# A change to a kernel

A Trainium2 kernel in Tile. Each change is traced through the code before it is run; then its result is given, and at the end why.

## The inputs

From the reference program:

~~~python
D_MODEL = 1024
BATCH = 1
SEQ = 2048
DEPTH = 2
HEAD_DIM = 64
GRID_W = 64
NQ_A = 4
NKV_A = 2
NQ_B = 4
NKV_B = 2
NH_C = 4
NQ_D = 4
NKV_D = 2
DIFF_DIM = HEAD_DIM // 2
BRANCH_W = 4 * HEAD_DIM
D_MIX = 4 * BRANCH_W
D_IN = (2 * NQ_A + 2 * NKV_A) * HEAD_DIM + (2 * NQ_B + 2 * NKV_B) * HEAD_DIM + 4 * NH_C * HEAD_DIM + (2 * NQ_D + 2 * NKV_D) * 2 * DIFF_DIM
Q_BLOCK = 128
WINDOW = 128
NA_KH = 8
NA_KW = 16
ROPE_THETA = 10000.0
EPS = 1e-6
NEG_INF = -1e30
kernel_name = "hybrid_parallel_heads_encoder"
_drawn_inputs = setup_inputs
def setup_inputs(seed: int = 0) -> dict:
    key = jax.random.key(seed)
    ks = jax.random.split(key, 14)
    f32 = jnp.float32
    nrm = lambda k, shp: jax.random.normal(k, shp, dtype=f32)
    return {
        "x": nrm(ks[0], (BATCH, SEQ, D_MODEL)),
        "norm_g": 1.0 + 0.02 * nrm(ks[1], (DEPTH, D_MODEL)),
        "w_in": nrm(ks[2], (DEPTH, D_MODEL, D_IN)) * D_MODEL ** -0.5,
        "w_out": nrm(ks[3], (DEPTH, D_MIX, D_MODEL)) * D_MIX ** -0.5,
        "qn_a": 1.0 + 0.02 * nrm(ks[4], (DEPTH, HEAD_DIM)),
        "kn_a": 1.0 + 0.02 * nrm(ks[5], (DEPTH, HEAD_DIM)),
        "sink_b": 0.5 * nrm(ks[6], (DEPTH, NQ_B)),
        "rpb_c": 0.1 * nrm(ks[7], (DEPTH, NH_C, 2 * NA_KH - 1, 2 * NA_KW - 1)),
        "lam_q1": 0.1 * nrm(ks[8], (DEPTH, DIFF_DIM)),
        "lam_k1": 0.1 * nrm(ks[9], (DEPTH, DIFF_DIM)),
        "lam_q2": 0.1 * nrm(ks[10], (DEPTH, DIFF_DIM)),
        "lam_k2": 0.1 * nrm(ks[11], (DEPTH, DIFF_DIM)),
        "subln_d": 1.0 + 0.02 * nrm(ks[12], (DEPTH, 2 * DIFF_DIM)),
        "final_g": 1.0 + 0.02 * nrm(ks[13], (D_MODEL,)),
    }
def setup_inputs(seed=0):
    import zlib
    import numpy as np
    out = dict(_drawn_inputs(seed))
    spreads = {}
    factors = {'norm_g': 4.137,
     'qn_a': 8.0,
     'kn_a': 8.0,
     'sink_b': 8.0,
     'rpb_c': 8.0,
     'lam_k1': 4.473,
     'subln_d': 8.0,
     'final_g': 2.742}
    for name, (base, spread) in spreads.items():
        noise = np.random.default_rng([zlib.crc32(name.encode()), seed]).standard_normal(out[name].shape)
        drawn = base * np.exp(spread * noise) if base else spread * noise
        out[name] = __import__('jax').numpy.asarray(drawn.astype(out[name].dtype))
    for name, factor in factors.items():
        out[name] = (out[name] * factor).astype(out[name].dtype)
    return out
~~~

## The kernel

This version passes the check below. Parts that the changes do not touch are left out, as marked.

~~~python
import math
from itertools import cycle
from contextlib import ExitStack
import numpy as np
import concourse.bass as bass
import concourse.tile as tile
from concourse import mybir
from concourse._compat import with_exitstack
from concourse.masks import make_identity
F32 = mybir.dt.float32
F32R = mybir.dt.float32r
ACTF = mybir.ActivationFunctionType
ALU = mybir.AluOpType
AX = mybir.AxisListType
PSUM = bass.MemoryType.PSUM
DRAM = bass.MemoryType.DRAM
S = 2048
# ... lines 18 to 23 left out
GAP2 = 2
GAP3 = 0
KQ = 5
EVB = 3
EVC = 3
MS0 = 2
WPT = 13
WOU = 360
KA0 = 16
FR2 = 12.2
# ... lines 34 to 45 left out
def rope_table():
# ... lines 47 to 54 left out
    cc, sc = cs(t % 64, 32)
    cb, sb = cs(t, 64)
# ... lines 57 to 63 left out
def trunk_kernel(ctx, tc, x, norm_g, w_in, w_out, qn_a, kn_a, sink_b, rpb_c, lam_q1, lam_k1, lam_q2, lam_k2,
                 subln_d, final_g, rope, bmask, out, depth=DEPTH):
    nc = tc.nc
    V, A, G, PE = nc.vector, nc.scalar, nc.gpsimd, nc.tensor
    const = ctx.enter_context(tc.tile_pool(name="const", bufs=1, reuse_waits="tile"))
    lay = ctx.enter_context(tc.tile_pool(name="lay", bufs=1, reuse_waits="tile"))
    big = ctx.enter_context(tc.tile_pool(name="big", bufs=10, reuse_waits="tile"))
    big2 = ctx.enter_context(tc.tile_pool(name="big2", bufs=2, reuse_waits="tile"))
    dr = ctx.enter_context(tc.tile_pool(name="dr", bufs=1, space=DRAM))
    idr = const.tile([128, 128], F32R, name="idr")
    with tc.tile_pool(name="idp", bufs=1) as idp:
# ... lines 75 to 159 left out
    def out_proj(l, mx_d, mid=None):
        last = l == depth - 1
        with tc.tile_pool(name="ost", bufs=2, reuse_waits="tile") as ost, tc.tile_pool(name="xp", bufs=2, reuse_waits="tile") as xp, \
                tc.tile_pool(name="os", bufs=4, reuse_waits="tile") as osm, tc.tile_pool(name="ms", bufs=2, reuse_waits="tile") as msp, \
                tc.tile_pool(name="yps", bufs=4, space=PSUM, reuse_waits="tile") as yps:
# ... lines 165 to 215 left out
    wo_tiles, ms_first = [], []
# ... lines 217 to 225 left out
    for l in range(depth):
# ... lines 227 to 258 left out
        ks_d = {(g, b): dr.tile([128, 4, 256 if g == "C" else 128], F32, name=f"ks{g}{l}_{b}") for g in "ABC" for b in range(4)}
# ... lines 260 to 265 left out
        def load_w(wp, st, k, c0, w, act=False, s=None, wt=None):
            if s is None:
                s = st.tile([128, w], F32, tag="st", name="wst")
            nc.sync.dma_start(out=s, in_=w_in[l, k * 128:(k + 1) * 128, c0:c0 + w])
            if wt is None:
                wt = wp.tile([128, 2, w], F32R, tag="w", name="wt")
# ... lines 272 to 278 left out
        def in_proj_k(z, h, wk, k):
            kc = slice(k * 128, (k + 1) * 128)
            PE.matmul(z, lhsT=h[:, 0, kc], rhs=wk[:, 0, :], start=(k == 0), stop=False)
            yield
            PE.matmul(z, lhsT=h[:, 0, kc], rhs=wk[:, 1, :], start=False, stop=False)
            yield
            PE.matmul(z, lhsT=h[:, 1, kc], rhs=wk[:, 0, :], start=False, stop=(k == KD - 1))
# ... lines 286 to 307 left out
        dvx = ExitStack()
        dv = dvx.enter_context(tc.tile_pool(name="dv", bufs=2, reuse_waits="tile"))
        with tc.tile_pool(name="wd", bufs=16, reuse_waits="tile") as wp, tc.tile_pool(name="st", bufs=3, reuse_waits="tile") as st:
            ws = []
            def load_wd():
                stage = []
                if l == 0:
                    for _ in range(2):
                        b = big.tile([128, 5, 384], F32, tag="b", name="wst0")
                        stage += [b[:, i, :] for i in range(5)]
                for c in range(2):
                    ws.append([load_w(wp, st, k, OFF_D + 384 * c, 384, l == 0 and k % 2 == 0, stage.pop(0) if stage else None)
# ... lines 320 to 322 left out
            p1 = ExitStack()
            xtp = p1.enter_context(tc.tile_pool(name="xt", bufs=2, reuse_waits="tile"))
            xh = p1.enter_context(tc.tile_pool(name="xh", bufs=2, reuse_waits="tile"))
            zp = p1.enter_context(tc.tile_pool(name="zd", bufs=2, reuse_waits="tile"))
            zps = p1.enter_context(tc.tile_pool(name="zps", bufs=4, space=PSUM, reuse_waits="tile"))
            tps = p1.enter_context(tc.tile_pool(name="tps", bufs=4, space=PSUM, reuse_waits="tile"))
            vd = big.tile([128, NT, 128], F32, tag="b", name="vd")
            for c in range(2):
                kd0.append(big2.tile([128, S], F32R, tag="b", name="kd0"))
            def x_tile(t):
                xt = xtp.tile([128, D], F32R if l else F32, tag="x", name="xt")
                nc.sync.dma_start(out=xt.bitcast(F32) if l else xt, in_=xres[t])
                h = make_ht(l, t, xt, big if t < HALF else xh, tps, zp)
# ... lines 336 to 345 left out
            def d_post(t, z1, z2):
                rs = rstd[l][:, t:t + 1]
                zq = zp.tile([128, 384], F32, tag="zq", name="zq")
                A.activation(zq, z1, ACTF.Copy, scale=rs)
                zg = zp.tile([128, 256], F32, tag="zg", name="zg")
                V.tensor_scalar(vd[:, t, :], z2[:, 0:128], rs, 0.0, op0=ALU.mult, op1=ALU.add)
                A.activation(zg, z2[:, 128:384], ACTF.Copy, scale=rs)
                gs = zp.tile([128, 2, 128], F32, tag="gs", name="gs")
                gate(zp, zg, gs.rearrange("p a b -> p (a b)"))
# ... lines 355 to 357 left out
                cos, sin = load_rope(zp, t, 256, 32)
                r1, r2 = rope_parts(zp, zq.rearrange("p (h w) -> p h w", h=12), 12, 32, 1, cos, sin)
                qk = zp.tile([128, 12, 32], F32, tag="qk", name="qk")
                G.tensor_tensor(qk, r1, r2, op=ALU.add)
                sp = zp.tile([128, 4, 4, 32], F32R, tag="sp", name="sp")
# ... lines 363 to 367 left out
            def d_stack(t, qk, sp):
                ts = slice(t * 128, (t + 1) * 128)
                p = tps.tile([128, 512], F32, tag="t", name="qT")
                for i in range(2):
                    PE.transpose(p[:, i * 128:(i + 1) * 128], qk[:, 4 * i:4 * i + 4, :].rearrange("p a b -> p (a b)"), idn)
                qt = zp.tile([128, 2, 2, 128], F32R, tag="qt", name="qt")
# ... lines 374 to 379 left out
                p = tps.tile([128, 512], F32, tag="t", name="kT")
# ... lines 381 to 384 left out
                k1 = zp.tile([128, 256], F32R, tag="k1", name="k1")
# ... lines 386 to 389 left out
            for t in range(NT):
                h = hs.pop(t)
                if t == WPT:
                    wb = big.tile([128, 4, 2, 256], F32R, tag="b", name="wb")
                    for k in range(4):
                        s = st.tile([128, 384], F32, tag="st", name="wst")
                        wpre.append(load_w(wp, st, k, OFF_A, 256, True, s[:, 0:256], wb[:, k]))
# ... lines 397 to 399 left out
                for c in range(2):
                    z = zps.tile([128, 384], F32, tag="z", name="z")
                    for k in range(KD):
                        for _ in in_proj_k(z, h, ws[c][k], k):
                            pass
                    zs.append(z)
                cur = d_post(t, *zs)
                if prev is not None:
# ... lines 408 to 410 left out
            p1.close()
        with tc.tile_pool(name="sm", bufs=6, reuse_waits="tile") as sm, \
                tc.tile_pool(name="ov", bufs=2, reuse_waits="tile") as ov, tc.tile_pool(name="pp", bufs=2, reuse_waits="tile") as pp, \
                tc.tile_pool(name="sps", bufs=3, space=PSUM, reuse_waits="tile") as sps, tc.tile_pool(name="ops", bufs=1, space=PSUM, reuse_waits="tile") as ops, \
                tc.tile_pool(name="tps2", bufs=2, space=PSUM, reuse_waits="tile") as tps:
            later = []
            ev = [0]
            vt, kt = {}, {}
            tpool = cycle([tps])
            def evac(dst, src, mode):
                ev[0] += 1
                if mode and ev[0] % mode == 0:
# ... lines 423 to 433 left out
            def flush():
                while later:
                    later.pop(0)[1]()
            def dense_scores(q_list, k_ap, scale, nscale, zacc, p):
                mx = sm.tile([128, 4], F32, tag="mx", name="mx")
                for j in range(4):
                    s = sps.tile([128, 512], F32, tag="s", name="S")
                    c = j * 512
                    for i, q in enumerate(q_list):
                        PE.matmul(s, lhsT=q, rhs=k_ap[:, c:c + 512], start=(i == 0), stop=(i == len(q_list) - 1))
                    V.tensor_scalar(p[:, c:c + 512], s, 1.0, None, op0=ALU.mult, op1=ALU.max, accum_out=mx[:, j:j + 1])
                    tick()
                    if j < 3:
                        yield
                nm = sm.tile([128, 1], F32, tag="nm", name="nm")
                jk = sm.tile([128, 4], F32, tag="jk", name="jk")
                V.tensor_scalar(jk, mx, nscale, None, op0=ALU.mult, op1=ALU.min, accum_out=nm)
                A.activation(p, p, ACTF.Exp, bias=nm, scale=scale, accum_out=zacc)
            def dense_front(u, i):
                p, c = u["p"], slice(i * 256, (i + 1) * 256)
                tp = next(tpool).tile([128, 512], F32, tag="t", name="PTp")
                for h in range(2):
                    for a in range(2):
                        j = i * 2 + a
                        PE.transpose(tp[:, (h * 2 + a) * 128:(h * 2 + a + 1) * 128], p[:, h, j * 128:(j + 1) * 128], idn)
                evac(p[:, :, c], tp.rearrange("p (h k) -> p h k", h=2), u["ev"])
            def dense_back(u):
                js = range(NT) if u["fixed"] else range(NT - 1, -1, -1)
                for n, j in enumerate(js):
                    a = j % 2
                    PE.matmul(u["o"][a * 64:(a + 1) * 64, 0:256], lhsT=u["v"](0, j), rhs=u["p"][:, :, j * 128:(j + 1) * 128],
                              start=(n < 2), stop=(n >= NT - 2))
            def small_front(u, i):
# ... lines 467 to 473 stand in the diff
                        PE.transpose(tp[0:kw, (a * 2 + h) * 128:(a * 2 + h + 1) * 128], ws[h][:, j * kw:(j + 1) * kw], idn)
                w = len(js) * 256
                evac(u["pt"][0:kw, i * 512:i * 512 + w], tp[0:kw, 0:w], u["ev"])
            def small_back(u):
                n, kw = u["n"], u.get("kw", 128)
                for j in range(n):
                    for h in range(2):
                        PE.matmul(u["o"][h * 64:(h + 1) * 64, u["oc"]:u["oc"] + 128], lhsT=u["v"](h, j),
                                  rhs=u["pt"][0:kw, (j * 2 + h) * 128:(j * 2 + h + 1) * 128], start=(j == 0), stop=(j == n - 1))
# ... lines 483 to 486 left out
            def finish2(gg, os, t, fb, o, fp=None, cm=None):
                tp = o if fp is None else fp()[:, 0:128]
                PE.transpose(tp, gg.rearrange("p a b -> p (a b)"), idn)
                if cm is None:
                    m = ov.tile([128, 128], F32, tag="m", name="mix")
                    V.tensor_tensor(m, tp, os, op=ALU.mult)
                    nc.sync.dma_start(out=mx_d[t][:, fb, :], in_=m)
                else:
                    rg, ch = divmod(t, 2)
                    if ch == 0:
                        cm[fb] = cm["pool"].tile([128, 4, 2, 32], F32, tag=f"mc{fb}", name="mixc")
                    m = cm[fb]
                    V.tensor_tensor(m[:, :, ch, :], tp.rearrange("p (r c) -> p r c", r=4), os.rearrange("p (r c) -> p r c", r=4), op=ALU.mult)
                    if ch == 1:
                        for k in range(2):
                            nc.sync.dma_start(out=mx_d[2 * rg + k][:, fb, :], in_=m[:, 2 * k:2 * k + 2, :, :].rearrange("p r x c -> p (r x c)"))
            def take_o(u):
                os = ov.tile([128, 128], F32, tag="os", name="os", bufs=4)
                o = u["o"]
                if u["par"]:
# ... lines 507 to 510 left out
                else:
                    A.copy(os, o[:, u["oc"]:u["oc"] + 128])
                return os
            def fin_plain(u):
                os = take_o(u)
                gg = finish(u["g"], u["rz"])
                for _ in range(u["fd"]):
                    yield
                finish2(gg, os, u["t"], u["fb"], u["o"][:, 256 + u["oc"]:384 + u["oc"]], None, u.get("cm"))
            def fin_d(u):
# ... lines 521 to 528 stand in the diff
                s2 = sm.tile([128, 2], F32, tag="s2", name="s2")
                V.tensor_tensor(s2, tp[:, 0:2], rz2, op=ALU.mult)
                V.tensor_tensor(s2, s2, rz2, op=ALU.mult)
# ... lines 532 to 540 stand in the diff
                V.reciprocal(rz, zt)
                V.tensor_scalar(rz, rz, 0.5, 0.0, op0=ALU.mult, op1=ALU.add)
                return rz
            def load_gate(g, t, i):
                gt = ov.tile([128, 128], F32, tag="gt", name="gt", bufs=7)
                if g == "C":
                    rg, ch = divmod(t, 2)
                    src = bass.AP(tensor=gc_d.tensor, offset=gc_d.offset + (256 * rg + 32 * ch) * 256 + i * 128,
                                  ap=[[16384, 4], [256, 32], [1, 128]])
                    nc.sync.dma_start(out=gt, in_=src)
                else:
                    nc.sync.dma_start(out=gt, in_=(gd_d[t] if g == "D" else gs_d[g, t])[:, i, :])
                return gt
# ... lines 554 to 561 stand in the diff
                for g in groups:
                    ends.append((ends[-1] if ends else 0) + sum(u["ns"] for u in g))
                def s_all():
                    for g in groups:
                        for u in g:
                            for _ in u["s"](u):
                                cnt[0] += 1
                                yield
                sg = s_all()
                fa = 0.0
                def fillers(n):
                    nonlocal fa
# ... lines 574 to 576 left out
                    adv(fill, k)
# ... lines 578 to 581 left out
                def slot(target):
                    fin_all()
                    n = max(0, math.ceil(target - 1e-6) - cnt[0])
                    for _ in range(n):
                        next(sg, None)
                        fillers(f_rate / n)
                    if n == 0:
                        fillers(f_rate)
                while cnt[0] < ends[0]:
                    next(sg)
# ... lines 592 to 597 stand in the diff
                    while cnt[0] < ends[k]:
                        next(sg)
                    flush()
# ... lines 601 to 609 stand in the diff
                    flush()
                    for u in g:
                        u["get_o"](u)
                    for u in g:
                        u["back"](u)
                    for u in g:
                        fins.append(u["fin"](u))
                while fins:
                    fin_all()
                    fillers(f_rate)
            def own_o(u):
                u["o"] = ops.tile([128, 512], F32, tag="o", name="O")
            def d_scores(u):
                kv, t = u["kv"], u["t"]
                q = u["qp"].tile([128, 4, 128], F32R, tag="qd", name="qd")
                for c in range(2):
                    nc.sync.dma_start(out=q[c * 64:(c + 1) * 64, :, :].bitcast(F32).rearrange("p m q -> p (m q)"),
                                      in_=qd_d[t][kv].rearrange("a d m q -> (a d) (m q)"))
                u["g"] = load_gate("D", t, kv)
                u["p"] = pp.tile([128, 2, S], F32, tag="p", name="P")
                u["rz"] = sm.tile([128, 2], F32, tag="rz2", name="rz2")
                for g in range(2):
                    zt = sm.tile([128, 2], F32, tag="zt", name="zt")
                    p1 = u["p1"].tile([128, S], F32, tag="p1", name="P1")
                    for c in range(2):
                        yield from dense_scores([q[:, g * 2 + c, :]], u["k"](c), SC32, -SC32, zt[:, c:c + 1], p1 if c else u["p"][:, g, :])
                        if c == 0:
                            yield
                    def comb(p0=u["p"][:, g, :], p1=p1, zt=zt, g=g):
                        rz = sm.tile([128, 2], F32, tag="rz", name="rz")
                        V.reciprocal(rz, zt)
                        V.tensor_copy(u["rz"][:, g:g + 1], rz[:, 0:1])
                        cf = sm.tile([128, 1], F32, tag="cf", name="cf")
                        V.scalar_tensor_tensor(cf, zt[:, 0:1], nlam, rz[:, 1:2], op0=ALU.mult, op1=ALU.mult)
# ... lines 644 to 651 stand in the diff
                    ss = sm.tile([128, H], F32, tag="ss6", name="ss6")
                    V.tensor_reduce(ss, sq, axis=AX.X, op=ALU.add)
                    return rsqrt(sm, ss, H, 1.0 / 64, "a")
                def rope_ab(grp, t, z3):
                    if grp == "A":
                        cos, sin = load_rope(zp, t, 0, 64)
                        return rope_parts(zp, z3, z3.shape[1], 64, 2, cos, sin)
                    cos, sin = load_rope(zp, t, 128, 64)
                    return rope_parts(zp, z3, z3.shape[1], 64, 1, cos, sin)
                def q_chunk(grp, t, z):
                    rs = rstd[l][:, t:t + 1]
                    zq = zp.tile([128, 256], F32, tag="zq", name="zq")
# ... lines 664 to 670 left out
                    qs = zp.tile([128, 4, 64], F32, tag="qs", name="qs", bufs=3)
# ... lines 672 to 674 left out
                def q_store(grp, t, qs):
                    p = zps.tile([128, 256], F32, tag="z", name="qT")
                    for i in range(2):
                        PE.transpose(p[:, i * 128:(i + 1) * 128], qs[:, i * 128:(i + 1) * 128], idn)
                    qt = zp.tile([128, 2, 2, 128], F32R, tag="qt", name="qt")
# ... lines 680 to 685 left out
                def kv_chunk(grp, t, z):
                    rs = rstd[l][:, t:t + 1]
                    zq = zp.tile([128, 256], F32, tag="zq", name="zkv")
                    A.activation(zq, z, ACTF.Copy, scale=rs)
                    nc.sync.dma_start(out=vs_d[grp][:, t, :], in_=zq[:, 128:256])
                    ks = zp.tile([128, 2, 64], F32, tag="ks", name="ks")
# ... lines 692 to 699 left out
                def g_chunk(grp, t, z):
                    rs = rstd[l][:, t:t + 1]
                    zg = zp.tile([128, 256], F32, tag="zq", name="zg")
                    A.activation(zg, z, ACTF.Copy, scale=rs)
                    gs = zp.tile([128, 2, 128], F32, tag="gs", name="gs")
                    gate(zp, zg, gs.rearrange("p a b -> p (a b)"))
                    nc.sync.dma_start(out=gc_d[t * 128:(t + 1) * 128, :].rearrange("p (a b) -> p a b", a=2) if grp == "C" else gs_d[grp, t],
                                      in_=gs)
                def cq_chunk(grp, t, z):
                    rs = rstd[l][:, t:t + 1]
                    qs = zp.tile([128, 4, 64], F32, tag="qs", name="qs", bufs=3)
# ... lines 711 to 713 left out
                def qc_store(t, qs):
                    p = zps.tile([128, 256], F32, tag="z", name="qT")
                    for i in range(2):
                        PE.transpose(p[:, i * 128:(i + 1) * 128], qs[:, i * 128:(i + 1) * 128], idn)
                    if t % 2 == 0:
                        qcp[0] = zp.tile([128, 2, 2, 2, 4, 32], F32R, tag="qc", name="qc", bufs=1)
                    r0 = (t % 2) * 2
                    qt = qcp[0]
                    for x in range(2):
                        px = p.rearrange("p (k r x c) -> p x k r c", k=2, r=2, x=2)[:, x]
                        hi, lo = qt[:, x, :, 0, r0:r0 + 2, :], qt[:, x, :, 1, r0:r0 + 2, :]
                        A.copy(hi, px)
                        V.tensor_tensor(lo, px, hi.bitcast(F32), op=ALU.subtract)
# ... lines 727 to 730 left out
                def ck_chunk(grp, t, z):
                    zv = zp.tile([128, 256], F32, tag="zq", name="zv")
                    A.activation(zv, z, ACTF.Copy, scale=rstd[l][:, t:t + 1])
                    nc.sync.dma_start(out=ks_d["C", t // 4][:, t % 4, :], in_=zv)
                def cv_chunk(grp, t, z):
                    zv = zp.tile([128, 256], F32, tag="zq", name="zv")
# ... lines 737 to 741 left out
                for g, off in (("A", OFF_A), ("B", OFF_B)):
                    ab += [(g, off, q_chunk), (g, off + 256, kv_chunk), (g, off + 512, g_chunk)]
                cc = [("C", OFF_C, cq_chunk), ("C", OFF_C + 256, ck_chunk), ("C", OFF_C + 512, cv_chunk), ("C", OFF_C + 768, g_chunk)]
                order = [ab[0], cc[1], ab[1], cc[2], ab[3], cc[0], ab[4], ab[2], ab[5], cc[3]]
                plan = [(c, range(h * HALF, h * HALF + HALF)) for h in range(2) for c in order]
                pend_all = []
                def build_ka0():
                    k0 = big.tile([128, S], F32R, tag="b", name="kA0")
                    kt["A"] = [k0]
                    for b in range(8):
                        kl = zp.tile([128, 2, 64], F32R, tag="kl", name="kl0")
                        nc.sync.dma_start(out=kl.bitcast(F32), in_=ks_d["A", b // 2][:, (b % 2) * 2:(b % 2) * 2 + 2, 0:64])
                        yield
                        p = zps.tile([128, 256], F32, tag="z", name="kT0")
# ... lines 756 to 760 left out
                        yield
                side = build_ka0()
                def filler():
# ... lines 764 to 768 left out
                    pend = pend_all
# ... lines 770 to 772 left out
                    wcur = wpre + [load_w(wp, st, k, plan[0][0][1], 256) for k in range(len(wpre), KD)]
                    for i, ((grp, c0, post), tiles) in enumerate(plan):
                        nxt = plan[i + 1] if i + 1 < len(plan) else None
                        wnext = []
                        if i == 6:
                            build_rep(l, bbp)
                        for n, t in enumerate(tiles):
                            lastt = n == len(tiles) - 1
                            if t not in resident:
                                h = big.tile([128, 2, D], F32R, tag="b", name="ht2")
# ... lines 783 to 785 left out
                            z = zps.tile([128, 256], F32, tag="z", name="z")
                            for k in range(KD):
                                for _ in in_proj_k(z, h, wcur[k], k):
                                    yield
                                if k == KQ and len(pend) > 1:
                                    pend.pop(0)()
                                if k == 2 and i >= KA0:
                                    next(side, None)
                                if lastt and nxt and len(wnext) < KD:
                                    wnext.append(load_w(wp, st, len(wnext), nxt[0][1], 256))
                                yield
                            pend.append(post(grp, t, z) or (lambda: None))
                            if nxt and t not in nxt[1]:
                                resident.pop(t)
                                m = nxt[1][n] if len(nxt[1]) == len(tiles) else None
                                if m is not None and m not in resident:
                                    h = big.tile([128, 2, D], F32R, tag="b", name="ht2")
                                    nc.sync.dma_start(out=h.bitcast(F32), in_=ht_d[l, m])
                                    resident[m] = h
                            progress[0] += 1
# ... lines 806 to 812 stand in the diff
                            if (kv, c) not in kds:
                                k_ = big2.tile([128, S], F32R, tag="b", name="kdt")
                                nc.sync.dma_start(out=k_.bitcast(F32), in_=kd_d[0][:, c, :])
                                kds[kv, c] = k_
# ... lines 817 to 835 stand in the diff
                vt[g] = v
            def load_vc(rg):
                w0, nr = c_window(rg)
                v = big.tile([128, 2, 4, 256], F32, tag="b", name="vc")
                for ch in range(2):
                    nc.sync.dma_start(out=v[0:120, ch, 0:nr // 3, :], in_=vc_d[ch, w0:w0 + nr].rearrange("(j r) c e -> (r c) j e", r=3))
                return v
            def k_load(ql, g, b):
                kls = []
                for pr in range(2 if g == "C" else 1):
                    kl = ql.tile([128, 4, 128], F32R, tag="kl", name="kl")
                    nc.sync.dma_start(out=kl.bitcast(F32), in_=ks_d[g, b][:, :, pr * 128:(pr + 1) * 128])
                    kls.append((pr, kl))
                return kls
            def k_build(g, b, kls):
                c = slice(b * 512, (b + 1) * 512)
                for pr, kl in kls:
                    p = tps.tile([128, 512], F32, tag="t", name="kT")
                    for i in range(4):
                        transpose_raw(p[:, i * 128:(i + 1) * 128], kl[:, i, :])
                    if g != "A":
                        k0 = kt[g][2 * pr]
                        A.copy(k0[0:64, c], p[0:64, :])
                        V.tensor_tensor(k0[64:128, c], p[0:64, :], k0[0:64, c].bitcast(F32), op=ALU.subtract)
                    k1 = kt[g][2 * pr + 1]
                    A.copy(k1[64:128, c], p[64:128, :])
                    V.tensor_tensor(k1[0:64, c], p[64:128, :], k1[64:128, c].bitcast(F32), op=ALU.subtract)
            def q_batch(qst, g, t, h0, n):
                x = "A" if g == "A" else "X"
                q = qst.tile([128, n * 256], F32R, tag="q" + x, name="q", bufs=3 if g == "A" else 2)
                for hh in range(2):
                    nc.sync.dma_start(out=q[hh * 64:(hh + 1) * 64, :].bitcast(F32),
                                      in_=qc_d[t // 2][:, t % 2].rearrange("d h k a q -> d (h k a q)") if g == "C" else
                                      qs_d[g, t][:, h0:h0 + n].rearrange("d m a q -> d (m a q)"))
                if g == "C":
                    qv = q.rearrange("p (h k a q) -> p h k a q", h=2, k=2, a=2)
                    return [[qv[:, m % 2, m // 2, a, :] for m in range(4)] for a in range(2)]
                qv = q.rearrange("p (m a q) -> p m a q", a=2, q=128)
                return [[qv[:, m, a, :] for m in range(n)] for a in range(2)]
            def a_scores(u):
                kv, t = u["kv"], u["t"]
                u["pre"]()
                qh, qlo = u["q"]()
                u["g"] = load_gate("A", t, kv)
                zt = sm.tile([128, 2], F32, tag="zt", name="zt")
                u["p"] = pp.tile([128, 2, S], F32, tag="p", name="P")
                for g in range(2):
                    yield from dense_scores([qh[g], qlo[g]], kt["A"][kv], rr_a[:, t, kv * 2 + g:kv * 2 + g + 1],
                                            nrr_a[:, t, kv * 2 + g:kv * 2 + g + 1], zt[:, g:g + 1], u["p"][:, g, :])
                    if g == 0:
                        yield
                u["rz"] = half_recip(zt)
                yield
            def b_scores(u):
                kv, t = u["kv"], u["t"]
                qh, qlo = u["q"]()
                u["g"] = load_gate("B", t, kv)
                j0, j1 = max(t - 1, 0), min(t + 2, NT)
# ... lines 894 to 900 stand in the diff
                    PE.matmul(s[:, 0:n], lhsT=qh[h], rhs=kt["B"][kv][:, j0 * 128:j1 * 128], start=True, stop=False)
                    PE.matmul(s[:, 0:n], lhsT=qlo[h], rhs=kt["B"][kv][:, j0 * 128:j1 * 128], start=False, stop=True)
                    V.tensor_tensor_reduce(out=p[:, g, 0:n], in0=s[:, 0:n], in1=bm[:, mo:mo + n], scale=1.0, scalar=-3e38,
                                           op0=ALU.add, op1=ALU.max, accum_out=mx[:, g:g + 1])
                    if g == 0:
                        yield
                nm = sm.tile([128, 2], F32, tag="nm2", name="nm2")
                V.scalar_tensor_tensor(nm, mx, -SC64, nsnk[:, kv * 2:kv * 2 + 2], op0=ALU.mult, op1=ALU.min)
                es = sm.tile([128, 2], F32, tag="es", name="es")
                V.tensor_tensor(es, snk[:, kv * 2:kv * 2 + 2], nm, op=ALU.add)
                A.activation(es, es, ACTF.Exp)
                zt = sm.tile([128, 2], F32, tag="ztb", name="ztb")
                for g in range(2):
                    A.activation(p[:, g, 0:n], p[:, g, 0:n], ACTF.Exp, bias=nm[:, g:g + 1], scale=SC64, accum_out=zt[:, g:g + 1])
# ... lines 915 to 918 left out
                u["v"] = lambda h, j: vt["B"][:, j0 + j, kv * 64:(kv + 1) * 64]
                yield
            def c_scores(u):
                pr, t = u["kv"], u["t"]
                rg, ch = divmod(t, 2)
                u["pre"]()
                qh, qlo = u["q"]()
                u["g"] = load_gate("C", t, pr)
                w0, nr = c_window(rg)
# ... lines 928 to 934 stand in the diff
                    s = sps.tile([128, 512], F32, tag="s", name="Sc")
                    for i, qq in enumerate((qh, qlo)):
                        PE.matmul(s[:, 0:n].rearrange("p (r c) -> p r c", c=40), lhsT=qq[h], rhs=kc, start=(i == 0), stop=(i == 1))
                    V.tensor_tensor_reduce(out=p[:, g, 0:n], in0=s[:, 0:n], in1=bias[:, h, :], scale=1.0, scalar=-3e38,
                                           op0=ALU.add, op1=ALU.max, accum_out=mx[:, g:g + 1])
                    if g == 0:
                        yield
                nm = sm.tile([128, 2], F32, tag="nm2", name="nm2")
                V.tensor_scalar(nm, mx, -SC64, 0.0, op0=ALU.mult, op1=ALU.add)
                zt = sm.tile([128, 2], F32, tag="ztb", name="ztb")
                for g in range(2):
                    A.activation(p[:, g, 0:n], p[:, g, 0:n], ACTF.Exp, bias=nm[:, g:g + 1], scale=SC64, accum_out=zt[:, g:g + 1])
# ... lines 947 to 949 left out
                u["v"] = lambda h, j: vc[0:120, ch, j, (pr * 2 + h) * 64:(pr * 2 + h + 1) * 64]
                yield
            def a_unit(kv, t, q, pre):
                return dict(kv=kv, t=t, s=a_scores, par=True, ev=EVA1 if kv else EV3, ns=8, nv=8, fin=fin_plain, fb=kv, q=q, pre=pre,
                            front=dense_front, back=dense_back, get_o=own_o, oc=0, fixed=True, fd=4,
# ... lines 955 to 981 stand in the diff
                        builds.extend((g, b, [e]) for e in kls)
                    if t < NT:
                        g = "BC"[ps]
                        nk = None
                        if ps == 0 and t % 4 == 2 and t < 14:
                            nk = "B", t // 4 + 1
# ... lines 988 to 1003 stand in the diff
                            load_bias(l, edge[3], 7, 1)
                        if ps == 1 and t == 2:
                            bint[0] = big2.tile([128, 4, 512], F32, tag="b", name="bint0")[:, :, 0:480]
                            load_bias(l, bint[0], 3, 0)
                        if ps == 0 and t == 8:
                            edge[1] = bint[1][:, :, 0:360]
# ... lines 1010 to 1018 stand in the diff
                    rg, ch = divmod(t, 2)
                    if ch == 0 and pr == 0:
                        cc_["v"] = load_vc(rg)
# ... lines 1022 to 1050 stand in the diff
_INS = ['x', 'norm_g', 'w_in', 'w_out', 'qn_a', 'kn_a', 'sink_b', 'rpb_c', 'lam_q1', 'lam_k1', 'lam_q2', 'lam_k2',
        'subln_d', 'final_g', 'rope', 'bmask']
_OUTS = [((1, 2048, 1024), 'float32')]
def constants():
    return {"rope": rope_table(), "bmask": b_mask()}
def kernel(**inputs):
# ... lines 1057 to 1059 left out
    from concourse import mybir as _mybir
    from concourse.bass_utils import run_bass_kernel_spmd as _run
    inputs = dict(inputs, **constants())
    nc = _bacc.Bacc("TRN2", target_bir_lowering=False, num_devices=1)
    arrays, args = {}, []
    for name in _INS:
        a = _np.ascontiguousarray(inputs[name])
        arrays[f"in_{name}_dram"] = a
        args.append(nc.dram_tensor(f"in_{name}_dram", a.shape, _mybir.dt.from_np(a.dtype), kind="ExternalInput").ap())
    for i, (shape, dtype) in enumerate(_OUTS):
        dt = _mybir.dt.from_np(_np.dtype(dtype))
        args.append(nc.dram_tensor(f"out_{i}_dram", shape, dt, kind="ExternalOutput").ap())
# ... lines 1072 to 1076 left out
~~~

## The check

Each version is built for the chip and then run in the instruction-level simulator with its race detector on. The run must end, and the outputs must be finite and agree with the reference within bounds. A version can fail by a data race, a semaphore race, a deadlock, NaN or inf, wrong values, a read of memory that it has not written, or a refusal by the build. The simulator fills memory that was never written with NaN and refuses most reads of bytes that still belong to an earlier tile. Tile gives a tile its slot at its first write; tiles of one tag take their slots in the order in which the code first writes them, while other ready work may be reordered; a deadlock over slots is found when the kernel is built.

## Change 1, to the kernel above

~~~diff
--- before.py
+++ after.py
@@ -467,7 +467,7 @@
                 ws, n, kw = u["ws"], u["n"], u.get("kw", 128)
                 js = [j for j in (2 * i, 2 * i + 1) if j < n]
                 if i == 0:
-                    u["pt"] = u["ptp"].tile([128, 1024], F32, tag="pt", name="PT")
+                    u["pt"] = X["pt"].tile([128, 1024], F32, tag="pt", name="PT")
                 tp = next(tpool).tile([128, 512], F32, tag="t", name="PTp")
                 for a, j in enumerate(js):
                     for h in range(2):
@@ -521,8 +521,8 @@
                 os = take_o(u)
                 sq = ov.tile([128, 128], F32, tag="sq", name="sq")
                 A.activation(sq, os, ACTF.Square)
-                yield
-                yield
+                for _ in range(u.get("f1", 2)):
+                    yield
                 tp = u["fp"]()
                 PE.matmul(tp[:, 0:2], lhsT=sq, rhs=bones, start=True, stop=True)
                 rz2 = u["rz"]
@@ -532,9 +532,8 @@
                 rr = rsqrt(sm, s2, 2, 1.0 / 64, "d")
                 V.tensor_tensor(rr, rr, rz2, op=ALU.mult)
                 gg = finish(u["g"], rr)
-                yield
-                yield
-                yield
+                for _ in range(u.get("f2", 3)):
+                    yield
                 finish2(gg, os, u["t"], u["fb"], u["o"], u["fp"])
             def half_recip(zt):
                 rz = sm.tile([128, 2], F32, tag="rzh", name="rzh")
@@ -554,8 +553,9 @@
             def adv(g, n):
                 for _ in range(n):
                     next(g, None)
-            def drive(groups, gap, fill, f_rate, extra=None):
+            def drive(groups, fill, f_rate, extra):
                 fins = []
+                k3 = len(units_d)
                 cnt = [0]
                 step = [0]
                 ends = []
@@ -592,6 +592,7 @@
                     fillers(f_rate / 2)
                 for k, g in enumerate(groups):
                     nf = sum(u["nv"] for u in g)
+                    gap = g[0].get("gap", 0)
                     more = ends[k + 1] - ends[k] if k + 1 < len(groups) else 0
                     for i in range(gap):
                         slot(ends[k] + more * (i + 1) / (nf + gap))
@@ -601,9 +602,10 @@
                     i = 0
                     for u in g:
                         for f in range(u["nv"]):
-                            if extra:
-                                extra(step[0])
-                            step[0] += 1
+                            if k >= k3 - 1:
+                                extra(step[0] if k >= k3 else f - 10)
+                            if k >= k3:
+                                step[0] += 1
                             u["front"](u, f)
                             i += 1
                             slot(ends[k] + more * (gap + i) / (nf + gap))
@@ -644,8 +646,12 @@
                         V.scalar_tensor_tensor(p0, p1, cf, p0, op0=ALU.mult, op1=ALU.add)
                     later.append([2, comb])
                     yield
-            with tc.tile_pool(name="st2", bufs=5, reuse_waits="tile") as st, tc.tile_pool(name="w2", bufs=10, reuse_waits="tile") as wp, \
-                    tc.tile_pool(name="z2", bufs=2, reuse_waits="tile") as zp, tc.tile_pool(name="zps2", bufs=2, space=PSUM, reuse_waits="tile") as zps:
+            if True:
+                ph2 = ExitStack()
+                st = ph2.enter_context(tc.tile_pool(name="st2", bufs=5, reuse_waits="tile"))
+                wp = ph2.enter_context(tc.tile_pool(name="w2", bufs=10, reuse_waits="tile"))
+                zp = ph2.enter_context(tc.tile_pool(name="z2", bufs=2, reuse_waits="tile"))
+                zps = ph2.enter_context(tc.tile_pool(name="zps2", bufs=2, space=PSUM, reuse_waits="tile"))
                 def sumsq_heads(z, rs, H):
                     sq = zp.tile([128, H, 64], F32, tag="sq4", name="sq4", bufs=1)
                     A.activation(sq.rearrange("p h w -> p (h w)"), z, ACTF.Square, scale=rs)
@@ -806,7 +812,9 @@
                         wcur = wnext
                 progress = [0]
                 fill = filler()
-                with tc.tile_pool(name="bb", bufs=1, reuse_waits="tile") as bbp, tc.tile_pool(name="p1", bufs=1, reuse_waits="tile") as p1p:
+                bbp = ph2.enter_context(tc.tile_pool(name="bb", bufs=1, reuse_waits="tile"))
+                p1p = ph2.enter_context(tc.tile_pool(name="p1", bufs=1, reuse_waits="tile"))
+                if True:
                     kds = {(0, 0): kd0[0], (0, 1): kd0[1]}
                     def get_kd(kv):
                         def f(c):
@@ -817,19 +825,13 @@
                             return kds[kv, c]
                         return f
                     units = [dict(kv=kv, t=t, k=get_kd(kv), qp=dv, s=d_scores, par=True, ns=16, nv=8, ev=0, fin=fin_d, fb=6 + kv,
-                                  p1=p1p, fixed=False, front=dense_front, back=dense_back, get_o=own_o,
+                                  p1=p1p, fixed=False, gap=GAP2, front=dense_front, back=dense_back, get_o=own_o,
                                   v=lambda h, j, kv=kv: vd[:, j, kv * 64:(kv + 1) * 64]) for kv in range(2) for t in range(NT)]
                     for u in units:
                         u["fp"] = lambda: tps.tile([128, 512], F32, tag="t", name="fin")
                     for u in units[-2:]:
-                        u["fp"] = lambda: zps.tile([128, 256], F32, tag="z", name="fin")
-                    drive([[u] for u in units], GAP2, fill, FR2)
-                for _ in fill:
-                    pass
-                for f in pend_all:
-                    f()
-                for _ in side:
-                    pass
+                        u["f1"], u["f2"] = 3, 5
+                    units_d = [[u] for u in units]
             def load_v(g):
                 v = big2.tile([128, NT, 128], F32, tag="b", name=f"v{g}")
                 nc.sync.dma_start(out=v, in_=vs_d[g])
@@ -894,7 +896,7 @@
                 n = (j1 - j0) * 128
                 mo = 0 if t > 0 else 128
                 mx = sm.tile([128, 2], F32, tag="mxb", name="mxb")
-                p = u["pp"].tile([128, 2, 384], F32, tag="p", name="Pb")
+                p = X["px"].tile([128, 2, 384], F32, tag="p", name="Pb")
                 for g in range(2):
                     h = kv * 2 + g
                     s = sps.tile([128, 512], F32, tag="s", name="Sb")
@@ -928,7 +930,7 @@
                 n = nr * 40
                 bias, vc = u["bias"]()
                 mx = sm.tile([128, 2], F32, tag="mxb", name="mxb")
-                p = u["pp"].tile([128, 2, 480], F32, tag="p", name="Pc")
+                p = X["px"].tile([128, 2, 480], F32, tag="p", name="Pc")
                 for g in range(2):
                     h = pr * 2 + g
                     kc = kt["C"][h].rearrange("p (r c) -> p r c", c=64)[:, w0:w0 + nr, 24 * ch:24 * ch + 40]
@@ -955,27 +957,41 @@
                             v=lambda h, j: vt["A"][:, j, kv * 64:(kv + 1) * 64])
             def pair_o(u):
                 if u["kv"] == 0:
-                    o_bc.append(ops2.tile([128, 512], F32, tag="o", name="Obc"))
+                    o_bc.append(X["ops2"].tile([128, 512], F32, tag="o", name="Obc"))
                 u["o"] = o_bc[-1]
             o_bc = []
-            def small_unit(sc, i, t, q, px, fb, ns, nv, bias=None, pre=lambda: None):
-                return dict(kv=i, t=t, s=sc, par=False, ev=EVC if sc is c_scores else EVB, ns=ns, nv=nv, fin=fin_plain, fb=fb, q=q, pp=px, bias=bias, pre=pre,
-                            front=small_front, back=small_back, get_o=pair_o, oc=128 * i, ptp=ptp, fd=5 + 2 * i)
-            with tc.tile_pool(name="qst", bufs=2, reuse_waits="tile") as qst, tc.tile_pool(name="ql", bufs=2, reuse_waits="tile") as ql, \
-                    tc.tile_pool(name="cb", bufs=1, reuse_waits="tile") as cb, tc.tile_pool(name="px", bufs=4, reuse_waits="tile") as px, \
-                    tc.tile_pool(name="pt", bufs=2, reuse_waits="tile") as ptp, \
-                    tc.tile_pool(name="ops2", bufs=1, space=PSUM, reuse_waits="tile") as ops2, \
-                    tc.tile_pool(name="tps3", bufs=1, space=PSUM, reuse_waits="tile") as tps3:
-                tpool = cycle([tps, tps, tps3])
+            def small_unit(sc, i, t, q, fb, ns, nv, bias=None, pre=lambda: None):
+                return dict(kv=i, t=t, s=sc, par=False, ev=EVC if sc is c_scores else EVB, ns=ns, nv=nv, fin=fin_plain, fb=fb, q=q, bias=bias, pre=pre,
+                            front=small_front, back=small_back, get_o=pair_o, oc=128 * i, fd=5 + 2 * i)
+            X, ph3 = {}, ExitStack()
+            loaded, builds = [], []
+            bint = [None, None]
+            cc_, edge = {}, {}
+            cm, qq = {}, {}
+            def switch():
+                nonlocal tpool
+                for _ in fill:
+                    pass
+                for f in pend_all:
+                    f()
+                for _ in side:
+                    pass
+                flush()
+                ph2.close()
+                for nm, bufs in (("qst", 2), ("ql", 2), ("cb", 1), ("px", 4), ("pt", 2)):
+                    X[nm] = ph3.enter_context(tc.tile_pool(name=nm, bufs=bufs, reuse_waits="tile"))
+                for nm in ("ops2", "tps3"):
+                    X[nm] = ph3.enter_context(tc.tile_pool(name=nm, bufs=1, space=PSUM, reuse_waits="tile"))
+                ph3.enter_context(tc.manual_schedule(engines={mybir.EngineType.PE}))
+                tpool = cycle([tps, tps, X["tps3"]])
+                bint[1] = X["cb"].tile([128, 4, 480], F32, name="bint1")
+                cm["pool"] = X["cb"]
+                prep(0, 0)
+                kt["B"] = [big.tile([128, S], F32R, tag="b", name=f"kB{i}") for i in range(2)]
+                builds.extend(("B", 0, [e]) for e in k_load(X["ql"], "B", 0))
                 load_v("A")
-                kt["B"] = [big.tile([128, S], F32R, tag="b", name=f"kB{i}") for i in range(2)]
-                k_build("B", 0, k_load(ql, "B", 0))
                 load_v("B")
-                loaded, builds = [], []
-                bint = [None, cb.tile([128, 4, 480], F32, name="bint1")]
-                cc_, edge = {}, {}
-                cm = {"pool": cb}
-                qq = {}
+            if True:
                 def prep(ps, t):
                     while loaded:
                         g, b, kls = loaded.pop(0)
@@ -988,16 +1004,16 @@
                         if ps == 0 and t == 4:
                             kt["A"].append(big.tile([128, S], F32R, tag="b", name="kA1"))
                         if ps == 0 and 4 <= t < 8:
-                            loaded.append(("A", t - 4, k_load(ql, "A", t - 4)))
+                            loaded.append(("A", t - 4, k_load(X["ql"], "A", t - 4)))
                         if nk:
-                            loaded.append((*nk, k_load(ql, *nk)))
+                            loaded.append((*nk, k_load(X["ql"], *nk)))
                         if ps == 0 and t == 14:
-                            edge[0] = cb.tile([128, 4, 360], F32, tag="bedge", name="bedge")
+                            edge[0] = X["cb"].tile([128, 4, 360], F32, tag="bedge", name="bedge")
                             load_bias(l, edge[0], 0, 0)
                         if ps == 1 and t == 3:
                             load_bias(l, bint[1], 3, 1)
                         if ps == 1 and t == 8:
-                            edge[2] = cb.tile([128, 4, 360], F32, tag="bedge", name="bedge")
+                            edge[2] = X["cb"].tile([128, 4, 360], F32, tag="bedge", name="bedge")
                             load_bias(l, edge[2], 7, 0)
                         if ps == 1 and t == 14:
                             edge[3] = bint[0][:, :, 0:360]
@@ -1010,9 +1026,9 @@
                             load_bias(l, edge[1], 0, 1)
                             kt["C"] = [big.tile([128, S], F32R, tag="b", name=f"kC{i}") for i in range(4)]
                         if ps == 0 and t >= 12:
-                            loaded.append(("C", t - 12, k_load(ql, "C", t - 12)))
-                        qq["A", ps, t] = q_batch(qst, "A", t, 2 * ps, 2)
-                        qq[g, ps, t] = q_batch(qst, g, t, 0, 4)
+                            loaded.append(("C", t - 12, k_load(X["ql"], "C", t - 12)))
+                        qq["A", ps, t] = q_batch(X["qst"], "A", t, 2 * ps, 2)
+                        qq[g, ps, t] = q_batch(X["qst"], g, t, 0, 4)
                     elif ps == 0:
                         prep(1, 0)
                 def get_bias(t, pr):
@@ -1022,29 +1038,36 @@
                     if rg not in (0, 7):
                         return bint[ch], cc_["v"]
                     return edge[ch + (2 if rg else 0)], cc_["v"]
-                prep(0, 0)
                 units = []
                 for ps in range(2):
                     for t in range(NT):
                         units.append(a_unit(ps, t, lambda t=t, ps=ps: qq["A", ps, t], lambda t=t, ps=ps: prep(ps, t + 1)))
                         for i in range(2):
                             if ps == 0:
-                                units.append(small_unit(b_scores, i, t, lambda t=t: qq["B", 0, t], px, 2 + i, 2,
+                                units.append(small_unit(b_scores, i, t, lambda t=t: qq["B", 0, t], 2 + i, 2,
                                                         (min(t + 2, NT) - max(t - 1, 0) + 1) // 2))
                             else:
-                                units.append(small_unit(c_scores, i, t, lambda t=t: qq["C", 1, t], px, 4 + i, 2, 2,
+                                units.append(small_unit(c_scores, i, t, lambda t=t: qq["C", 1, t], 4 + i, 2, 2,
                                                         lambda t=t, i=i: get_bias(t, i)))
                                 units[-1]["cm"] = cm
+                def a_first(u):
+                    switch()
+                    for _ in range(3):
+                        yield
+                    yield from a_scores(u)
                 def ex3(step):
                     if builds and step % 3 == 1:
                         k_build(*builds.pop(0))
-                    if step == WOU:
+                    if step == WOU and not wo_tiles:
                         for k in range(KD):
                             if k == MS0:
                                 ms_first.append(load_split(mx_d[0].rearrange("p a b -> p (a b)"), dv, "qd"))
                             wo_tiles.append(load_split(w_out[l, k * 128:(k + 1) * 128, :], dv, "qd"))
-                with tc.manual_schedule(engines={mybir.EngineType.PE}):
-                    drive([units[i:i + 3] for i in range(0, len(units), 3)], GAP3, iter(()), 0, ex3)
+                first = units[0]
+                first["ns"] += 3
+                first["s"] = a_first
+                drive(units_d + [units[i:i + 3] for i in range(0, len(units), 3)], fill, FR2, ex3)
+                ph3.close()
         dvx.close()
         prev_mx = mx_d
     out_proj(depth - 1, prev_mx)
~~~

### Trace

1. Hunks in order.
- `small_front`: the `pt` pool comes from `X`.
- `fin_d`: yields become `f1`/`f2`, defaults 2 and 3.
- `drive`: `gap` per group, `k3`, and `extra` from group k3-1.
- The z2/w2/st2/zps2/bb/p1 pools move to `ph2`.
- D units: `gap=GAP2`. The last two lose `zps` as `fp` and get 3 and 5. Draining moves out.
- b/c scores: `px` comes from `X`.
- `switch()` drains, closes `ph2`, opens the phase-3 pools plus PE manual order, and runs the first loads.
- `prep`: pools via `X`.
- `a_first`: 3 extra yields. One `drive` covers both phases. `WOU` gets a `not wo_tiles` guard.

2. When does `switch` run? `units_d` has 32 groups, so k3=32. For k=30 the last slot target is ends[30]+16·10/10 = ends[31], so cnt stands at ends[31] entering k=31. There gap=2, nv=8, and more=11+2+2=15. Slot 1 has target +1.5, n=2. The first `next(sg)` resumes `d_scores` of unit 31 past its last yield, it ends, and `a_first` begins: `switch()` runs in the first gap slot of k=31.

3. Do the yield counts match? `d_scores` gives per g 3+1+3+1=8, thus 16. `a_scores` gives 3+1+3+1=8, and `first["ns"]` is 8+3=11 with three added yields. `b_scores` gives 2. The increment of `ns` precedes `drive`, which builds `ends`. Counts agree.

4. Are generators re-entered? `slot` calls `fin_all()`, then `next(sg, None)`, then `fillers`. While `switch` runs `for _ in fill`, neither `fill` nor `side` is executing. Afterwards `adv` does `next(g, None)` on an exhausted generator, harmless at FR2.

5. Does anything use a `ph2` pool after `ph2.close()`? `p1p` tiles: all of unit 31's were allocated, and the last `comb`, which reads P1, is emitted by `drive`'s own `flush()` at the end of k=30, before `switch` and the close. `zp`/`zps` closures in `pend_all` and `build_ka0` are drained first. `bbp` is used at i == 6 of `filler`, drained. Unit 30's and 31's finishes come later, and once used `zps`; that override is removed, so `fp` draws from `tps`, which outlives both. `qp=dv`, `pp`, `ov`, `sm` are outer pools. Nothing printed reaches a closed pool.

6. PSUM banks: sps 3 + ops 1 + tps 2 + zps2 2 = 8. After the close: 3+1+2+ops2 1+tps3 1 = 8. Two kib-bank tiles each, [128,512] F32 = 2048 bytes. The two sets never stand open together, and SBUF sets are likewise swapped, not added.

7. New names: `X["qst"]`, `"ql"`, `"cb"`, `"px"`, `"pt"` are set in `switch` before `prep(0, 0)`. `X["ops2"]` is first read in `pair_o` at k=32. `bint[1]` is allocated before `edge[1] = bint[1][...]` in `prep(0,8)`. `cm["pool"]` is set long before a C finish. `prep` is a later `def` of the same function, bound before `drive` is called. `nonlocal tpool` finds `tpool = cycle([tps])` in the enclosing function.

8. kB order: `k_build("B", 0, ...)` used to run up front; who writes kB before `b_scores` reads columns 0..255? For k=31 the argument is f-10 = -10..-3; Python gives -8 % 3 = 1, so f=2 pops the single build. `b_scores` starts once cnt passes 11 of 15, that is slot 8 (1.5·8=12), which follows f=5. The build covers columns 0..511 of both kB tiles and comes first in the code. The next builds follow the old step numbering, since `step[0]` advances only for k >= k3.

9. Can kB's slot in `big` deadlock? vd stays live until the back of unit 31, which on manually ordered PE follows the build's transposes. If kB needed vd's slot, `A.copy` would wait for it, holding a tps bank. Live in `big` at that point: vd and kA0; the resident ht tiles have had their last reads in the drained filler. Eight of ten slots can free without the back, and slots come from a free pool. Closed by the count.

10. `big2` (2 slots): load_v A and B replace the two kdt tiles of kv=1. Their last readers, unit 31's score matmuls, are already issued at `switch`. vs_d was written by `kv_chunk`, and the DMA reads follow it as tracked DRAM tiles. No PE instruction later than the load is needed to free them.

11. PE in order with `pp` (2 slots): A unit 0's P takes unit 30's slot; unit 30's back was emitted at the end of k=30. `ops` has 1 slot: unit 31's O needs `take_o` of unit 30, made in slot 1 of k=31; A0's O needs `take_o` of unit 31, made in slot 1 of k=32. Fin length: 1+3+5 = 9 calls against 10 slots (2+8 at k=31; 8+1+1 at k=32). Each finish ends inside the next group.

12. tps bank use by `fin_d`: the matmul into `tp` is read at once by the `s2` multiply, with no yield between; `finish2` takes a fresh tile and reads it at once. No tps tile is held across another PE request. The Trainium skill says accumulation bits are cleared per bank and quadrant by a starting matmul; each such tile owns its bank, so none disturbs another.

13. Gates: `gt` has 7 buffers. Worst at k=32: unit 31, A0, b0, b1, A1 and two more b = 7, and unit 31's goes at its fourth call. `os` (4) holds one or two D tiles there. The bufs of `finish`'s tile are left out.

14. `if step == WOU and not wo_tiles`: step reaches 380 per layer (188+192), so 360 occurs once. The guard skips layer 1 if `wo_tiles` still holds layer 0's entries. Those lines of `out_proj` are left out; the earlier code appended again each layer, which a list left uncleared would have doubled. No printed line shows a fault.

15. Closing: `ph3.close()` leaves manual order first, then tps3 down to qst, after all fins have drained inside `drive`, and before the outer `with` ends. Last in, first out holds throughout.

16. Weighing: no step reached a failure. The riskiest new access is the kB write during unit 31's fronts under PE program order, closed by `ex3` firing at f=2 and by eight free `big` slots. Remaining doubt lies in entering `manual_schedule` mid-stream and in the hidden lines. The forecast is that the version passes.

Verdict before the run: it passes the check (chance of passing: 77 in 100).

### Result

The version passed the check. It also gave the right result on a Trainium2 chip.

## Why change 1 passed

A near version read memory that it had not written, or went out of bounds:

~~~text
RuntimeError: Attempt to read data for sbuf tensor kB0_14897 (id: 2313) accessed memory that's potentially conflicting with
  - ht2_8015 (line 808, id: 1234)
~~~

From that version to this one:

~~~diff
--- before.py
+++ after.py
@@ -604,5 +604,5 @@
                         for f in range(u["nv"]):
                             if k >= k3 - 1:
-                                extra(step[0])
+                                extra(step[0] if k >= k3 else f - 10)
                             if k >= k3:
                                 step[0] += 1
~~~

It most easily breaks at the first key block of branch B. `switch()` queues that build while the last D unit (k = 31) is still in its gap slots. `b_scores` of t = 0 follows in the same group: `a_first` has 11 yields, slots advance 1.5 yields each, so the first B score falls in slot 8, after front f = 5. `ex3` must therefore pop the build earlier. `extra(step[0] if k >= k3 else f - 10)` does so: f = 2 passes -8, and -8 % 3 is 1. `k_build` then writes columns 0 to 511 of both kB tiles before `b_scores` reads columns 0 to 255.

The near version passed `step[0]`, which stays 0 through k = 31, so `step % 3 == 1` never held and the build came only at step 1 of k = 32. The read was therefore written before any write of kB0. The message names that pair: kB0 read while its bytes still belonged to an `ht2` tile. The deciding rule is the checker's, shown by the message: most reads of a tile are refused before its own write has claimed bytes that an earlier tile held. The order that broke it comes from the code.

The trace in hindsight. The forecast was right. Step 8 decided it: the single queued build is popped at f = 2, and `b_scores` starts in slot 8, after f = 5. Recounted, the group needs 11 + 2 + 2 = 15 yields over 10 slots, and 8 · 1.5 = 12 is the first target past 11. The pass settles the doubts over entering manual PE order mid-stream and over the slot count in step 9, as far as this build and run go. Step 13 leaves the `finish` buffers open and step 14 rests on left-out `out_proj` lines; the result shows no failure from either.

To carry over. When two driver phases are merged so that the next phase's scores are written during the last group of the earlier one, evaluate the trigger that emits queued builds with its real counter values in that group, and check that it fires before the first read of the tile it fills.
